# Encoder kernel: reordered start-up loads, half of the softmax sums moved to a GpSimd all-reduce, output weights placed in the hidden-state buffer, new last-tile norm reduction

A Trainium2 kernel in Tile, reviewed for correctness before it was run.

## The reference

~~~python
import jax, jax.numpy as jnp
from jax import lax
import numpy as np
D_MODEL = 1024
BATCH = 1
SEQ = 1024
DEPTH = 1
D_MIX = D_MODEL
GROUP_W = D_MIX // 4
GRID_W = 64
NA_HEADS = 8
NA_HEAD_DIM = GROUP_W // NA_HEADS
NA_ROWS = 8
NA_COLS = 16
CONV_WIDTH = 31
POOL_WINDOWS = (2, 4, 8, 16)
POOL_GROUPS = len(POOL_WINDOWS)
POOL_GROUP_W = GROUP_W // POOL_GROUPS
SGU_HEADS = 4
SGU_HEAD_DIM = GROUP_W // SGU_HEADS
SGU_CHUNK = 128
D_IN = 8 * GROUP_W + D_MIX
RMS_EPS = 1e-6
LN_EPS = 1e-5
kernel_name = "hybrid_parallel_na_conv_pool_sgu_encoder"
def rmsnorm(x, g):
    xf = x.astype(jnp.float32)
    y = xf * lax.rsqrt(jnp.mean(xf * xf, axis=-1, keepdims=True) + RMS_EPS)
    return (y * g.astype(jnp.float32)).astype(x.dtype)
def layernorm(x, g, b):
    xf = x.astype(jnp.float32)
    mu = jnp.mean(xf, axis=-1, keepdims=True)
    var = jnp.mean(jnp.square(xf - mu), axis=-1, keepdims=True)
    y = (xf - mu) * lax.rsqrt(var + LN_EPS)
    return (y * g.astype(jnp.float32) + b.astype(jnp.float32)).astype(x.dtype)
def neighborhood_attention(q, k, v, rpb):
    B, S, _ = q.shape
    rows = S // GRID_W
    kh = min(NA_ROWS, rows)
    kw = NA_COLS
    H, dh = NA_HEADS, NA_HEAD_DIM
    r = jnp.arange(rows)
    row_start = jnp.clip(r - kh // 2, 0, rows - kh)
    row_idx = row_start[:, None] + jnp.arange(kh)[None, :]
    c = jnp.arange(GRID_W)
    col_start = jnp.clip(c - kw // 2, 0, GRID_W - kw)
    col_ok = (c[None, :] >= col_start[:, None]) & (c[None, :] < col_start[:, None] + kw)
    qg = q.reshape(B, rows, GRID_W, H, dh)
    kband = jnp.take(k.reshape(B, rows, GRID_W, H, dh), row_idx, axis=1)
    vband = jnp.take(v.reshape(B, rows, GRID_W, H, dh), row_idx, axis=1)
    s = jnp.einsum('brqhd,brjkhd->bhrqjk', qg, kband).astype(jnp.float32) * (dh ** -0.5)
    dr = row_idx - r[:, None]
    dc = jnp.clip(c[None, :] - c[:, None], -(kw - 1), kw - 1)
    idx_r = (dr + NA_ROWS - 1)[:, None, :, None]
    idx_c = (dc + NA_COLS - 1)[None, :, None, :]
    bias = rpb[:, idx_r, idx_c].astype(jnp.float32)
    s = jnp.where(col_ok[None, None, None, :, None, :], s + bias[None], -jnp.inf)
    p = jax.nn.softmax(s.reshape(B, H, rows, GRID_W, kh * GRID_W), axis=-1)
    p = p.reshape(B, H, rows, GRID_W, kh, GRID_W).astype(v.dtype)
    out = jnp.einsum('bhrqjk,brjkhd->brqhd', p, vband)
    return out.reshape(B, S, H * dh)
def conformer_conv(a, b, dw_w, dw_b, ln_g, ln_b, pw):
    h = a * jax.nn.sigmoid(b)
    h = lax.conv_general_dilated(h, dw_w[:, None, :], window_strides=(1,),
                                 padding=[(CONV_WIDTH // 2, CONV_WIDTH // 2)],
                                 dimension_numbers=('NWC', 'WIO', 'NWC'),
                                 feature_group_count=h.shape[-1]) + dw_b
    h = jax.nn.silu(layernorm(h, ln_g, ln_b))
    return h @ pw
def multiscale_pool(xc, pool_w, pool_scale):
    B, S, _ = xc.shape
    xg = xc.reshape(B, S, POOL_GROUPS, POOL_GROUP_W).astype(jnp.float32)
    csum = jnp.concatenate([jnp.zeros((B, 1, POOL_GROUPS, POOL_GROUP_W), jnp.float32),
                            jnp.cumsum(xg, axis=1)], axis=1)
    t = jnp.arange(S)[:, None]
    w = jnp.array(POOL_WINDOWS, dtype=jnp.int32)[None, :]
    lo = jnp.clip(t - w // 2, 0, S)
    hi = jnp.clip(t - w // 2 + w, 0, S)
    g_idx = jnp.arange(POOL_GROUPS)[None, :]
    win_sum = csum[:, hi, g_idx] - csum[:, lo, g_idx]
    count = (hi - lo).astype(jnp.float32)[None, :, :, None]
    pooled = (win_sum / count - xg).astype(xc.dtype)
    y = jnp.einsum('bsgc,gcd->bsgd', pooled, pool_w).reshape(B, S, GROUP_W)
    return y * pool_scale
def spatial_gating(u, v, ln_g, ln_b, ws, bs):
    B, S, _ = u.shape
    v = layernorm(v, ln_g, ln_b)
    vc = v.reshape(B, S // SGU_CHUNK, SGU_CHUNK, SGU_HEADS, SGU_HEAD_DIM)
    mixed = jnp.einsum('hpq,bnqhd->bnphd', ws, vc) + bs.T[None, None, :, :, None]
    return u * mixed.reshape(B, S, GROUP_W)
def setup_inputs(seed: int = 0) -> dict:
    key = jax.random.key(seed)
    ks = jax.random.split(key, 20)
    f32 = jnp.float32
    nrm = lambda k, shape, s: jax.random.normal(k, shape, f32) * s
    return {
        "x": nrm(ks[0], (BATCH, SEQ, D_MODEL), 1.0),
        "norm_g": 1.0 + nrm(ks[1], (DEPTH, D_MODEL), 0.02),
        "w_in": nrm(ks[2], (DEPTH, D_MODEL, D_IN), D_MODEL ** -0.5),
        "na_rpb": nrm(ks[3], (DEPTH, NA_HEADS, 2 * NA_ROWS - 1, 2 * NA_COLS - 1), 0.1),
        "conv_dw_w": nrm(ks[4], (DEPTH, CONV_WIDTH, GROUP_W), CONV_WIDTH ** -0.5),
        "conv_dw_b": nrm(ks[5], (DEPTH, GROUP_W), 0.02),
        "conv_ln_g": 1.0 + nrm(ks[6], (DEPTH, GROUP_W), 0.02),
        "conv_ln_b": nrm(ks[7], (DEPTH, GROUP_W), 0.02),
        "conv_pw": nrm(ks[8], (DEPTH, GROUP_W, GROUP_W), GROUP_W ** -0.5),
        "pool_w": nrm(ks[9], (DEPTH, POOL_GROUPS, POOL_GROUP_W, POOL_GROUP_W), POOL_GROUP_W ** -0.5),
        "pool_scale": 1.0 + nrm(ks[10], (DEPTH, GROUP_W), 0.02),
        "sgu_ln_g": 1.0 + nrm(ks[11], (DEPTH, GROUP_W), 0.02),
        "sgu_ln_b": nrm(ks[12], (DEPTH, GROUP_W), 0.02),
        "sgu_w": nrm(ks[13], (DEPTH, SGU_HEADS, SGU_CHUNK, SGU_CHUNK), SGU_CHUNK ** -0.5),
        "sgu_b": 1.0 + nrm(ks[14], (DEPTH, SGU_HEADS, SGU_CHUNK), 0.02),
        "w_out": nrm(ks[15], (DEPTH, D_MIX, D_MODEL), D_MIX ** -0.5),
        "final_g": 1.0 + nrm(ks[16], (D_MODEL,), 0.02),
    }
def reference(x, norm_g, w_in, na_rpb, conv_dw_w, conv_dw_b, conv_ln_g, conv_ln_b, conv_pw,
              pool_w, pool_scale, sgu_ln_g, sgu_ln_b, sgu_w, sgu_b, w_out, final_g):
    split_at = [GROUP_W * i for i in range(1, 9)]
    for l in range(DEPTH):
        h = rmsnorm(x, norm_g[l])
        z = h @ w_in[l]
        qa, ka, va, glu_a, glu_b, pool_in, sgu_u, sgu_v, gates = jnp.split(z, split_at, axis=-1)
        y_a = neighborhood_attention(qa, ka, va, na_rpb[l])
        y_b = conformer_conv(glu_a, glu_b, conv_dw_w[l], conv_dw_b[l], conv_ln_g[l], conv_ln_b[l], conv_pw[l])
        y_c = multiscale_pool(pool_in, pool_w[l], pool_scale[l])
        y_d = spatial_gating(jax.nn.gelu(sgu_u), jax.nn.gelu(sgu_v), sgu_ln_g[l], sgu_ln_b[l], sgu_w[l], sgu_b[l])
        y = jnp.concatenate([y_a, y_b, y_c, y_d], axis=-1) * jax.nn.silu(gates)
        x = x + y @ w_out[l]
    return rmsnorm(x, final_g)
_first_inputs = setup_inputs
def setup_inputs(seed=0):
    import zlib
    import numpy as np
    out = dict(_first_inputs(seed))
    spreads = {}
    factors = {'norm_g': 4.372,
     'na_rpb': 30.6,
     'conv_dw_b': 57.344,
     'conv_ln_g': 64.0,
     'conv_ln_b': 64.0,
     'pool_scale': 33.088,
     'sgu_ln_g': 45.603,
     'sgu_ln_b': 45.772,
     'sgu_b': 48.425,
     'final_g': 8.184}
    for name, (base, spread) in spreads.items():
        noise = np.random.default_rng([zlib.crc32(name.encode()), seed]).standard_normal(out[name].shape)
        drawn = base * np.exp(spread * noise) if base else spread * noise
        out[name] = __import__('jax').numpy.asarray(drawn.astype(out[name].dtype))
    for name, factor in factors.items():
        out[name] = (out[name] * factor).astype(out[name].dtype)
    return out
_narrow_inputs = setup_inputs
def setup_inputs(seed=0):
    out = dict(_narrow_inputs(seed))
    wider = {'na_rpb': 7.72,
     'conv_ln_g': 12.0,
     'conv_ln_b': 12.0,
     'pool_scale': 5.72,
     'sgu_ln_g': 5.89,
     'sgu_ln_b': 5.87,
     'sgu_b': 5.92,
     'final_g': 3.22}
    for name, times in wider.items():
        mean = out[name].mean()
        out[name] = (mean + times * (out[name] - mean)).astype(out[name].dtype)
    return out
_drawn_inputs = setup_inputs
def setup_inputs(seed=0):
    import zlib
    import numpy as np
    out = dict(_drawn_inputs(seed))
    spreads = {}
    factors = {}
    for name, (base, spread) in spreads.items():
        noise = np.random.default_rng([zlib.crc32(name.encode()), seed]).standard_normal(out[name].shape)
        drawn = base * np.exp(spread * noise) if base else spread * noise
        out[name] = __import__('jax').numpy.asarray(drawn.astype(out[name].dtype))
    for name, factor in factors.items():
        out[name] = (out[name] * factor).astype(out[name].dtype)
    return out
~~~

## The kernel before

This version passed the check below.

Parts that the change does not touch are left out, as marked.

~~~python
import numpy as np
from contextlib import ExitStack
import concourse.bass as bass
import concourse.tile as tile
from concourse import mybir
from concourse._compat import with_exitstack
F32 = mybir.dt.float32
F32R = mybir.dt.float32r
AF = mybir.ActivationFunctionType
ALU = mybir.AluOpType
AX = mybir.AxisListType
PSUM = bass.MemoryType.PSUM
P = 128
D = 1024
S = 1024
KO = D // P
TT = S // P
GW = 256
HEADS = 8
DH = 32
GRID = 64
ROWS = 16
KH = 8
KW = 16
NR = KH + 4
CONV = 31
HALF = CONV // 2
WINDOWS = (2, 4, 8, 16)
RMS_EPS = 1e-6
LN_EPS = 1e-5
NEG = -2.0 ** 100
PAD = 32
SW = S + 2 * PAD
NSLOT = 10
RAW = 4
FIRST = 2
POOL_LO = (0, 2)
LOADS = "T2 T3 x4 T4 x5 T5 x6 T6 x7 T7 x0 x1 x2 x3"
NWARM = 12
NOW = 9
EARLY0, EARLY1 = 1, 13
ATT0, ATT1, CONV0, CONV1, NORM1 = 18, 37, 4, 21, 33
T_Q, T_K, T_V, T_GA, T_GB, T_PO, T_U, T_SV, T_G = 0, 2, 4, 6, 8, 10, 12, 14, 16
def view(ap, dims):
    return bass.AP(tensor=ap.tensor, offset=ap.offset, ap=[list(ap.ap[0])] + dims)
@with_exitstack
def encoder_kernel(ctx: ExitStack, tc: tile.TileContext, a: dict, out: bass.AP):
    nc = tc.nc
    v, s, g, pe, ld = nc.vector, nc.scalar, nc.gpsimd, nc.tensor, nc.sync
    const = ctx.enter_context(tc.tile_pool(name="const", bufs=1))
    slots = ctx.enter_context(tc.tile_pool(name="slots", bufs=NSLOT))
    wpool = ctx.enter_context(tc.tile_pool(name="wpool", bufs=2))
    dram = ctx.enter_context(tc.tile_pool(name="dram", bufs=1, space=bass.MemoryType.DRAM))
    h_ctx, start_ctx = ExitStack(), ExitStack()
    hpool = h_ctx.enter_context(tc.tile_pool(name="hpool", bufs=1))
    psz = ctx.enter_context(tc.tile_pool(name="psz", bufs=2, space=PSUM))
    pss = ctx.enter_context(tc.tile_pool(name="pss", bufs=1, space=PSUM))
    pso = ctx.enter_context(tc.tile_pool(name="pso", bufs=1, space=PSUM))
    psv = ctx.enter_context(tc.tile_pool(name="psv", bufs=1, space=PSUM))
    psb = ctx.enter_context(tc.tile_pool(name="psb", bufs=1, space=PSUM))
    st = start_ctx.enter_context(tc.tile_pool(name="start", bufs=1))
    stx = start_ctx.enter_context(tc.tile_pool(name="startx", bufs=2))
    def slot(nm, dt=F32):
        return slots.tile([P, SW], dt, name=nm, tag="S")
    def vbank():
        return psv.tile([P, 512], F32, name="pv")
    def zbank():
        return psz.tile([P, 512], F32, name="z_ps", tag="z")
    def bbank():
        return psb.tile([P, 512], F32, name="b_ps", tag="b")
    x_t, xT_t = {}, {}
    bt = const.tile([P, HEADS, 2, NR, KW], F32, name="bt", tag="bt")
    pk = const.tile([P, 1670], F32, name="pk", tag="pk")
    def load_x(t):
        if t < 3:
            x_t[t] = bt.rearrange("p h a r i -> p (h a r i)")[:, t * D:(t + 1) * D]
        elif t == 4:
            x_t[t] = pk[:, 0:D]
        elif t in (6, 7):
            x_t[t] = wpool.tile([P, KO, P], F32, name="wraw").rearrange("p k c -> p (k c)")
        else:
            x_t[t] = st.tile([P, D], F32, name="x_sb", bufs=2)
        ld.dma_start(out=x_t[t], in_=a["x"][t * P:(t + 1) * P, :])
    def load_xT(t, part=0, parts=1):
        if part == 0:
            xT_t[t] = slot("xT_sb")[:, 0:D].rearrange("p (k t) -> p k t", k=KO)
        n = KO // parts
        ks = slice(part * n, part * n + n)
        ld.dma_start(out=xT_t[t][:, ks], in_=a["xT"][t][:, ks])
    wtm = []
    def load_w(n, parts=1):
        raw = (slot("wtm")[:, 0:1024] if n < 2 else st.tile([P, 1024], F32, name="wtm_raw", bufs=2)).rearrange(
            "p (k c) -> p k c", k=2)
        step = 2 // parts
        for k in range(0, 2, step):
            (s if parts == 2 and k == 0 else ld).dma_start(out=raw[:, k:k + step], in_=a["w_tm"][n][:, k:k + step])
        wtm.append((raw, st.tile([P, 2, 512], F32R, name=f"wtm_hi{n}"), st.tile([P, 2, 512], F32R, name=f"wtm_lo{n}")))
    pk_early = const.tile([P, 136], F32, name="pk_early")
    g_sb, ident = pk_early[:, 0:KO], pk_early[:, KO:KO + P]
    load_w(0, 2)
    ld.dma_start(out=pk_early, in_=a["pk_early"])
    load_xT(0, 0, 2)
    load_xT(1, 0, 2)
    load_w(1)
    load_xT(0, 1, 2)
    load_w(2)
    load_xT(1, 1, 2)
    load_w(3)
    for n in LOADS.split():
        (load_xT if n[0] == "T" else load_x)(int(n[1]))
    ones = const.tile([P, P], F32, name="ones")
    v.memset(ones, 1.0)
    warm = const.tile([P, 1], F32, name="warm")
    s.activation(out=warm, in_=ones[:, 0:1], func=AF.Sqrt)
    mean_w = const.tile([P, P], F32, name="mean_w")
# ... lines 116 to 118 left out
    icnt = pk[:, 76:110].rearrange("p (c k) -> p c k", c=2)
    rowm = pk[:, 110:134].rearrange("p (a r) -> p a r", a=2)
    pw = pk[:, 134:646].rearrange("p (c k) -> p c k", c=2)
    ws = pk[:, 646:1158].rearrange("p (h k) -> p h k", h=4)
    bsb = pk[:, 1158:1414].rearrange("p (c k) -> p c k", c=2)
    poolw = pk[:, 1414:1670].rearrange("p (c k) -> p c k", c=2)
    hhi = hpool.tile([P, KO, S], F32R, name="hhi")
    hlo = hpool.tile([P, KO, S], F32R, name="hlo")
    ss = st.tile([P, TT], F32, name="ss")
    eps = st.tile([P, 1], F32, name="eps")
    v.memset(eps, RMS_EPS)
    rstd = st.tile([P, TT], F32, name="rstd")
    va_d = dram.tile([SW, GW], F32, name="va_d")
    zpad = st.tile([2 * PAD, GW], F32, name="zpad")
    v.memset(zpad, 0.0)
    def h_raw(t, ks, e):
        xT = xT_t[t]
        ts = slice(t * P, (t + 1) * P)
        e.tensor_tensor(out=xT[:, ks], in0=xT[:, ks],
                        in1=g_sb[:, ks].unsqueeze(2).broadcast_to([P, ks.stop - ks.start, P]), op=ALU.mult)
        s.activation(out=hhi[:, ks, ts], in_=xT[:, ks], func=AF.Copy)
        v.tensor_tensor(out=hlo[:, ks, ts], in0=xT[:, ks], in1=hhi[:, ks, ts], op=ALU.subtract)
    def h_first(t, ks):
        xT = xT_t[t]
        ts = slice(t * P, (t + 1) * P)
        for k in range(ks.start, ks.stop):
            s.activation(out=hhi[:, k, ts], in_=xT[:, k], func=AF.Copy, scale=g_sb[:, k:k + 1])
            v.scalar_tensor_tensor(out=hlo[:, k, ts], in0=xT[:, k], scalar=g_sb[:, k:k + 1], in1=hhi[:, k, ts],
                                   op0=ALU.mult, op1=ALU.subtract)
    def h_rstd(*tiles):
        for t in tiles:
            s.activation(out=x_t[t], in_=x_t[t], func=AF.Square, accum_out=ss[:, t:t + 1])
        r = slice(tiles[0], tiles[-1] + 1)
        s.activation(out=rstd[:, r], in_=ss[:, r], func=AF.Sqrt, scale=1.0 / D, bias=eps)
        v.reciprocal(out=rstd[:, r], in_=rstd[:, r])
    def h_gain(t):
        g.tensor_tensor(out=xT_t[t], in0=xT_t[t], in1=g_sb.unsqueeze(2).broadcast_to([P, KO, P]), op=ALU.mult)
    def h_norm(t):
        xT = xT_t[t]
        ts = slice(t * P, (t + 1) * P)
        diag = stx.tile([P, P], F32, name="diag")
        v.tensor_scalar(out=diag, in0=ident, scalar1=rstd[:, t:t + 1], scalar2=None, op0=ALU.mult)
        rb = rbank(t)
        pe.matmul(rb, lhsT=ones, rhs=diag, start=True, stop=True)
        if t < FIRST:
            for k in range(KO):
                v.scalar_tensor_tensor(out=xT[:, k], in0=xT[:, k], scalar=g_sb[:, k:k + 1], in1=rb, op0=ALU.mult,
                                       op1=ALU.mult)
        else:
            v.tensor_tensor(out=xT, in0=xT, in1=rb.unsqueeze(1).broadcast_to([P, KO, P]), op=ALU.mult)
        s.activation(out=hhi[:, :, ts], in_=xT, func=AF.Copy)
        (g if t in POOL_LO else v).tensor_tensor(out=hlo[:, :, ts], in0=xT, in1=hhi[:, :, ts], op=ALU.subtract)
    def tm_mm(t, z, c):
        ts = slice(t * P, (t + 1) * P)
        _, hi, lo = wtm[c]
        for n, (ha, wa) in enumerate(((hhi, hi), (hlo, hi), (hhi, lo))):
            for k in range(2):
                pe.matmul(z, lhsT=ha[:, 2 * c + k, ts], rhs=wa[:, k, :], start=(c == 0 and n == 0 and k == 0),
                          stop=(c == 3 and n == 2 and k == 1))
    va_t, vn, vnv = {}, [], []
    def tm_out(t, z):
        if not vn:
            vn.extend(slot("vn") for _ in range(2))
            vnv.extend(w[:, 0:1024].rearrange("p (n c) -> p n c", c=P) for w in vn)
        sc = rstd[:, t:t + 1] if t < RAW else 1.0
        va = stx.tile([P, GW], F32, name="va")
        s.activation(out=va, in_=z[:, 0:GW], func=AF.Copy, scale=sc)
        for c in range(2):
            zc = z[:, GW + c * P:GW + (c + 1) * P]
            if t < RAW:
                v.tensor_scalar(out=vnv[c][:, t, :], in0=zc, scalar1=sc, scalar2=None, op0=ALU.mult)
            else:
                v.tensor_copy(out=vnv[c][:, t, :], in_=zc)
        for r in range(2):
# ... lines 193 to 197 left out
    r_sa = pss.tile([P, 2, 256], F32, name="sa", tag="sa").rearrange("p h x -> p (h x)")
    z34 = pss.tile([P, 2, 512], F32, name="sb", tag="sb")
    zs = [z0, z1, vbank(), z34[:, 0], z34[:, 1], pso.tile([P, 512], F32, name="ac")]
# ... lines 201 to 242 left out
    stat = st.tile([P, TT, 2], F32, name="stat")
    for c in range(2):
        s.activation(out=vn[c][:, 0:S], in_=vn[c][:, 0:S], func=AF.Gelu_apprx_tanh)
    for t in range(TT):
        bn = stx.tile([P, 2, 6], F32, name="bn")
# ... lines 248 to 250 left out
    srs = st.tile([P, TT], F32, name="srs")
# ... lines 252 to 267 left out
    dws = const.tile([P, 2, 16], F32, name="dws")
# ... lines 269 to 271 left out
    at = att_ctx.enter_context(tc.tile_pool(name="att", bufs=2, reuse_waits="tile"))
# ... lines 273 to 284 left out
    def bias_rows():
        s.activation(out=bt[:, :, 1, 4:NR, :], in_=bt[:, :, 0, 4:NR, :], func=AF.Copy)
        for m, rows in ((1, range(4)), (0, range(9, 12))):
            for r in rows:
                s.activation(out=bt[:, :, m, r, :], in_=bt[:, :, 0, r, :], func=AF.Identity, bias=rowm[:, m, r:r + 1])
    def low(lo, raw, hi):
        for w in range(0, 4, 2):
            g.tensor_tensor(out=lo[:, w:w + 2], in0=raw[:, w:w + 2], in1=hi[:, w:w + 2], op=ALU.subtract)
    def prep(n):
        ct = work[n][0]
        wts[ct] = []
        raw = wpool.tile([P, KO, P], F32 if n < NOW else F32R, name="wraw")
# ... lines 297 to 300 left out
        for q in range(2):
            part = raw[:, 4 * q:4 * q + 4]
            if n < NOW:
                hi = wpool.tile([P, 4, P], F32R, name="whi", bufs=3)
                lo = wpool.tile([P, 4, P], F32R, name="wlo", bufs=3)
                s.activation(out=hi, in_=part, func=AF.Copy)
                low(lo, part, hi)
            else:
                hi = part
                lo = wpool.tile([P, 4, P], F32R, name=("whi", "wlo")[q], bufs=3)
# ... lines 311 to 313 left out
    def ktile(h):
        if h not in kbuf:
            kbuf[h] = at.tile([P, SW], F32R, name=f"kst{h}", bufs=1)
        return kbuf[h]
    w_d = {}
    def split_ahead():
        for n in range(NOW, len(work)):
            w_d[n] = [dram.tile([P, KO, P], F32, name=f"w_d{n}_{i}") for i in range(2)]
            raw = at.tile([P, 1280], F32, name="T", bufs=3)[:, 0:D].rearrange("p (k c) -> p k c", k=KO)
# ... lines 323 to 332 left out
    def gemm_bank(ct, b):
        z = pso.tile([P, 512], F32, name="ac") if CONV1 < bank < ATT1 - 1 and bank % 3 == 0 else zbank()
# ... lines 335 to 343 left out
    q_d = dram.tile([2, P, 3, S], F32, name="q_d")
    k_d = dram.tile([2, P, 3, SW], F32, name="k_d")
    o_d = dram.tile([2, 4, 4, 256], F32, name="o_d")
    r_d = dram.tile([2, 4, S], F32, name="r_d")
    def evac_q(hg):
        hi, lo = qkt[hg][0:2]
        def f(b, z):
# ... lines 351 to 357 left out
        return f
    def evac_k(hg):
        hi, lo = qkt[hg][2:4]
        def f(b, z):
# ... lines 362 to 375 left out
    qm_d = dram.tile([P, S], F32, name="qm_d")
    kc_d = dram.tile([32, SW], F32, name="kc_d")
    for dst, name, rows, n in ((qm_d, "qmask", P, S), (kc_d, "kcol", 32, SW)):
        raw = at.tile([P, 1280], F32, name="T", bufs=3)[0:rows, 0:n]
        rnd = at.tile([P, 1280], F32R, name="T", bufs=3)[0:rows, 0:n]
        ld.dma_start(out=raw, in_=a[name])
        s.activation(out=rnd, in_=raw, func=AF.Copy)
        ld.dma_start(out=dst, in_=rnd.bitcast(F32))
    groups = [(hg, b) for hg in range(2) for b in range(4)]
    kst, vk, qst, pts = {}, {}, {}, {}
    def att_loads(gi):
        hg, b = groups[gi]
        vk[gi] = at.tile([P, 4, P], F32, name="vk")
        src = va_d[64 * b:64 * b + P, hg * P:(hg + 1) * P]
        ld.dma_start(out=vk[gi], in_=bass.AP(tensor=src.tensor, offset=src.offset,
                                             ap=[[GW, P], [256 * GW, 4], [1, P]]))
        qst[gi] = at.tile([P, 4, 256], F32R, name="qst")
        src = q_d[hg, 0:DH, 0, b * 256:(b + 1) * 256]
        ld.dma_start(out=qst[gi][0:96].bitcast(F32),
                     in_=bass.AP(tensor=src.tensor, offset=src.offset, ap=[[S, 96], [96 * S, 4], [1, 256]]))
        ld.dma_start(out=qst[gi][96:128].rearrange("p h x -> p (h x)").bitcast(F32), in_=qm_d[32 * b:32 * b + 32])
    def att_keys(hg, h):
        kst[hg, h] = ktile(h)
        ld.dma_start(out=kst[hg, h][0:96].bitcast(F32),
                     in_=k_d[hg, DH * h:DH * h + DH].rearrange("d n x -> (d n) x"))
        if hg == 0:
            ld.dma_start(out=kst[hg, h][96:128].bitcast(F32), in_=kc_d)
    def att_scores(j):
        gi, hp = j // 2, j % 2
        hg, b = groups[gi]
        if b == 0:
            for h in (2 * hp, 2 * hp + 1):
                att_keys(hg, h)
        if hp == 0 and gi not in qst:
            att_loads(gi)
        if hp == 1 and gi + 1 < len(groups) and groups[gi + 1][0] == hg:
            att_loads(gi + 1)
        h0 = 4 * hg + 2 * hp
        mf = bt[:, h0:h0 + 2].rearrange("p h a r i -> p h (a r i)")
        sa = pss.tile([P, 2, 256], F32, name="sa", tag="sa")
        sb = pss.tile([P, 2, 512], F32, name="sb", tag="sb")
        for i in range(2):
            h = 2 * hp + i
            kk, qq = kst[hg, h], qst[gi]
            def keys(kt):
                o = kt * 256 + 64 * b
                return kk[:, o:o + P]
            def qs(r0, r1):
                return qq[:, h, r0 * KW:r1 * KW]
            pe.matmul(sa[:, i, 0:128], lhsT=keys(0), rhs=qs(0, 8), start=True, stop=True)
            pe.matmul(sa[:, i, 128:256], lhsT=keys(3), rhs=qs(8, 16), start=True, stop=True)
            pe.matmul(sb[:, i, 0:192], lhsT=keys(1), rhs=qs(0, 12), start=True, stop=True)
            pe.matmul(sb[:, i, 192:384], lhsT=keys(2), rhs=qs(4, 16), start=True, stop=True)
        T = at.tile([P, 2, 640], F32, name="T", bufs=3)
        v.scalar_tensor_tensor(out=T[:, :, 0:256], in0=sa, scalar=DH ** -0.5, in1=mf[:, :, 64:320],
                               op0=ALU.mult, op1=ALU.add)
        v.scalar_tensor_tensor(out=T[:, :, 256:640], in0=sb[:, :, 0:384], scalar=DH ** -0.5, in1=mf,
                               op0=ALU.mult, op1=ALU.add)
        M = at.tile([P, 2, 256], F32, name="M", bufs=1)
        fold(M, T, ALU.max)
        R = at.tile([P, 2, 256], F32, name="R", bufs=3)
        g.partition_all_reduce(R.rearrange("p h x -> p (h x)"), M.rearrange("p h x -> p (h x)"), P,
                               bass.bass_isa.ReduceOp.max)
        pts[j] = (T, R)
    def att_exp(j):
        T, R = pts[j]
        rp = vbank().rearrange("p (h x) -> p h x", h=2)
        s.activation(out=rp, in_=R, func=AF.Copy)
        v.tensor_tensor(out=T[:, :, 0:256], in0=T[:, :, 0:256], in1=rp, op=ALU.subtract)
        tv = T[:, :, 256:640].rearrange("p h (a x) -> p h a x", a=2)
        v.tensor_tensor(out=tv, in0=tv, in1=view(rp[:, 0, 0:192], [[256, 2], [64, 2], [1, 192]]), op=ALU.subtract)
        s.activation(out=T, in_=T, func=AF.Exp)
        fold(R, T, ALU.add)
    def fold(o, T, op):
        v.tensor_tensor(out=o.rearrange("p h (a x) -> p h a x", a=2),
                        in0=T[:, :, 0:256].rearrange("p h (a x) -> p h a x", a=2),
                        in1=view(T[:, 0, 256:384], [[640, 2], [256, 2], [1, 128]]), op=op)
        mid = o[:, :, 64:192].rearrange("p h (a x) -> p h a x", a=2)
        v.tensor_tensor(out=mid, in0=mid, in1=view(T[:, 0, 448:512], [[640, 2], [-64, 2], [1, 64]]), op=op)
    def att_out(gi):
        hg, b = groups[gi]
        pv = vbank()
        for kt, c0, c1, o0 in ((0, 0, 128, 0), (3, 128, 256, 128), (1, 256, 448, 0), (2, 448, 640, 64)):
            for h in range(4):
                pe.matmul(pv[32 * h:32 * h + 32, o0:o0 + c1 - c0], lhsT=vk[gi][:, kt, 32 * h:32 * h + 32],
                          rhs=pts[2 * gi + h // 2][0][:, h % 2, c0:c1], start=(kt == 0), stop=(kt == 2),
                          skip_group_check=True)
        for h in range(4):
            pe.matmul(pv[32 * h:32 * h + 32, 256:512], lhsT=ones[:, 0:32], rhs=pts[2 * gi + h // 2][1][:, h % 2],
                      start=False, stop=True, skip_group_check=True)
        yw = ya[hg][:, 0:S].rearrange("p (r k c) -> p r k c", k=4, c=KW)
        s.activation(out=yw[:, :, b, :], in_=pv[:, 0:256].rearrange("p (r c) -> p r c", c=KW), func=AF.Copy)
        o = at.tile([P, 512], F32, name="sg")[:, 0:256]
        s.activation(out=o, in_=pv[:, 256:512], func=AF.Copy)
        ld.dma_start(out=o_d[hg, :, b], in_=o[0:P:DH])
        if b < 3:
            return
        den = at.tile([P, 32], F32, name="den", bufs=1)
        rec = at.tile([P, 2, 640], F32, name="T", bufs=3).rearrange("p h x -> p (h x)")[:, 0:S]
        ld.dma_start(out=den, in_=o_d[hg].rearrange("h k (x y) -> (h k x) y", y=32))
        v.reciprocal(out=den, in_=den)
        ld.dma_start(out=r_d[hg].rearrange("h (x y) -> (h x) y", y=32), in_=den)
        for h in range(4):
            ld.dma_start(out=rec[32 * h:32 * h + 32], in_=r_d[hg, h].partition_broadcast(DH))
        for k in range(2):
            rs = slice(8 * k, 8 * k + 8)
            v.tensor_tensor(out=yw[:, rs], in0=yw[:, rs],
                            in1=rec.rearrange("p (k r c) -> p r k c", k=4, c=KW)[:, rs], op=ALU.mult)
    def att_steps():
        n = 2 * len(groups)
        for j in range(n + 2):
            if j >= 3 and j % 2 == 1:
                att_out(j // 2 - 1)
            if j < n:
# ... lines 490 to 493 left out
    def evac_gb(c):
        h = hc[c]
        def f(b, z):
            if b == 0:
                v.memset(h[:, 0:HALF], 0.0)
                v.memset(h[:, HALF + S:2 * HALF + S], 0.0)
            s.activation(out=h[:, HALF + b * 512:HALF + (b + 1) * 512], in_=z, func=AF.Tanh, scale=0.5)
        return f
    def evac_ga(c):
        h = hc[c]
        def f(b, z):
            sl = slice(HALF + b * 512, HALF + (b + 1) * 512)
            v.scalar_tensor_tensor(out=h[:, sl], in0=h[:, sl], scalar=1.0, in1=z, op0=ALU.add, op1=ALU.mult)
        return f
    def conv_steps():
        for c in range(2):
            h, o = hc[c], cc[c]
            he = h.rearrange("p (n e) -> p n e", e=2)
            d0 = at.tile([P, 528], F32, name="d0", bufs=1)
            d1 = at.tile([P, 528], F32, name="d1", bufs=1)
            y0, y1 = o[:, 0:512], o[:, 512:1024]
            ac = pso.tile([P, 512], F32, name="ac")
            def tap(src, w):
                v.scalar_tensor_tensor(out=ac, in0=src, scalar=w, in1=ac, op0=ALU.mult, op1=ALU.add)
            s.activation(out=ac, in_=he[:, 0:512, 1], func=AF.Identity, scale=dws[:, c, 0:1], bias=cvec[:, 0, c:c + 1])
            for j in range(1, 16):
                tap(he[:, j:j + 512, 1], dws[:, c, j:j + 1])
                yield
            s.activation(out=y0, in_=ac, func=AF.Copy)
            v.tensor_tensor(out=d1[:, 0:526], in0=he[:, 1:527, 0], in1=he[:, 0:526, 1], op=ALU.subtract)
            yield
            for j in range(15):
                tap(d1[:, j:j + 512], dw2[:, c, j, 1:2])
                yield
            s.activation(out=y1, in_=ac, func=AF.Copy)
            s.activation(out=ac, in_=y0, func=AF.Copy)
            v.tensor_tensor(out=d0[:, 0:527], in0=he[:, 0:527, 0], in1=he[:, 0:527, 1], op=ALU.subtract)
            yield
            for j in range(16):
                tap(d0[:, j:j + 512], dw2[:, c, j, 0:1])
                yield
            s.activation(out=y0, in_=ac, func=AF.Copy)
    s_d = dram.tile([2, 4, 256], F32, name="s_d")
    def conv_norm():
# ... lines 538 to 554 left out
        o = at.tile([P, 512], F32, name="sg")[:, 0:256]
        s.activation(out=o, in_=var[:, 0:256], func=AF.Copy)
        ld.dma_start(out=s_d[0], in_=o[0:P:32])
        cr = const.tile([P, TT], F32, name="cr")
# ... lines 559 to 601 left out
    yc_d = dram.tile([2, P, S], F32, name="yc_d")
    def evac_p(c):
        x, ta, tb = pt[c]
        def f(b, z):
# ... lines 606 to 611 left out
            W = S + 16
            up, dn = slice(64, 128), slice(0, 64)
            g.tensor_tensor(out=ta[:, 1:W], in0=x[:, 0:W - 1], in1=x[:, 1:W], op=ALU.add)
            if c == 0:
                g.tensor_tensor(out=tb[up, 2:W - 1], in0=ta[up, 1:W - 2], in1=ta[up, 3:W], op=ALU.add)
            else:
                g.tensor_tensor(out=tb[:, 2:W - 1], in0=ta[:, 1:W - 2], in1=ta[:, 3:W], op=ALU.add)
                g.tensor_tensor(out=ta[:, 4:W - 3], in0=tb[:, 2:W - 5], in1=tb[:, 6:W - 1], op=ALU.add)
                g.tensor_tensor(out=tb[up, 8:W - 8], in0=ta[up, 4:W - 12], in1=ta[up, 12:W - 4], op=ALU.add)
            v.tensor_copy(out=tb[dn, 8:8 + S], in_=ta[dn, 8:8 + S])
            g.tensor_tensor(out=tb[:, 8:16], in0=tb[:, 8:16], in1=icnt[:, c, 0:8], op=ALU.mult)
            g.tensor_tensor(out=tb[:, S:8 + S], in0=tb[:, S:8 + S], in1=icnt[:, c, 8:16], op=ALU.mult)
            v.scalar_tensor_tensor(out=tb[:, 8:8 + S], in0=tb[:, 8:8 + S], scalar=icnt[:, c, 16:17], in1=x[:, 8:8 + S],
                                   op0=ALU.mult, op1=ALU.subtract)
            for q in range(2):
                ps = bbank()
                pe.matmul(ps, lhsT=poolw[:, c, :], rhs=tb[:, 8 + q * 512:8 + (q + 1) * 512], start=True, stop=True)
                s.activation(out=x[:, q * 512:(q + 1) * 512], in_=ps, func=AF.Copy, scale=cvec[:, 3, c:c + 1])
            ld.dma_start(out=yc_d[c], in_=x[:, 0:S])
        return f
    y = {0: ya[0], 1: ya[1], 2: yb[0], 3: yb[1], 6: ut[0], 7: ut[1]}
    y.update(yr)
    g1t = []
    def evac_g(kt, early):
        def f(b, z):
            br = y[kt]
            sl = slice(b * 512, (b + 1) * 512)
            if kt == 1 and b == 0:
                g1t.append(at.tile([P, 1280], F32, name="T", bufs=3))
            sg = g1t[0][:, sl] if kt == 1 else at.tile([P, 512], F32, name="sg")
            s.activation(out=sg, in_=z, func=AF.Tanh, scale=0.5)
            if early:
                v.tensor_tensor(out=z, in0=z, in1=br[:, sl], op=ALU.mult)
                v.scalar_tensor_tensor(out=br[:, sl], in0=sg, scalar=1.0, in1=z, op0=ALU.add, op1=ALU.mult)
            else:
                v.scalar_tensor_tensor(out=sg, in0=sg, scalar=1.0, in1=z, op0=ALU.add, op1=ALU.mult)
                if kt != 1:
                    v.tensor_tensor(out=br[:, sl], in0=sg, in1=br[:, sl], op=ALU.mult)
        return f
    work = []
    for c in range(2):
        work += [(T_GB + c, evac_gb(c)), (T_GA + c, evac_ga(c))]
    work += [(T_Q, evac_q(0)), (T_K, evac_k(0)), (T_PO, evac_p(0)), (T_PO + 1, evac_p(1))]
    work += [(T_U, evac_u(0)), (T_U + 1, evac_u(1)), (T_Q + 1, evac_q(1)), (T_K + 1, evac_k(1))]
    work += [(T_G + kt, evac_g(kt, n < 4)) for n, kt in enumerate((6, 7, 4, 5, 0, 2, 3, 1))]
    back = {T_G + kt: (yr[kt], yc_d[kt - 4]) for kt in (4, 5)}
    def done(bank, count, b0, b1):
        return 0 if bank < b0 else -(-count * (min(bank, b1) - b0 + 1) // (b1 - b0 + 1))
    att, conv, norm, ahead = att_steps(), conv_steps(), conv_norm(), split_ahead()
    prep(0)
    bank = 0
    for n, (ct, evac) in enumerate(work):
        if n + 1 < len(work):
            prep(n + 1)
        if n + 2 < len(work) and work[n + 2][0] in back:
            dst, src = back[work[n + 2][0]]
            ld.dma_start(out=dst[:, 0:S], in_=src)
        for b in ((1, 0) if n == 0 else (0, 1)):
            evac(b, gemm_bank(ct, b))
            bank += 1
# ... lines 672 to 678 left out
    for _ in att:
        pass
    for _ in norm:
        pass
    korder = (6, 7, 4, 5, 2, 3, 0, 1)
    yhi, ylo = {}, {}
    def ysplit(kt):
        if kt != 4:
            s.activation(out=yhi[kt], in_=y[kt][:, 0:S], func=AF.Copy)
        v.tensor_tensor(out=ylo[kt], in0=y[kt][:, 0:S], in1=yhi[kt], op=ALU.subtract)
    def wo_pair(j, half, hi, lo):
        raw = (at.tile([P, 4, 256], F32, name="qst").rearrange("p h x -> p (h x)").rearrange("p (q n) -> p q n", q=2)
               if (j, half) == (0, 0) else wpool.tile([P, 2, 512], F32, name="wraw"))
        kt = korder[2 * j]
        ld.dma_start(out=raw, in_=a["w_out"][kt * P:(kt + 2) * P, half * 512:(half + 1) * 512].rearrange(
            "(q p) n -> p q n", p=P))
        for q in range(2):
            s.activation(out=hi[q], in_=raw[:, q], func=AF.Copy)
            (v if (j, half) == (0, 0) else g).tensor_tensor(out=lo[q], in0=raw[:, q], in1=hi[q], op=ALU.subtract)
    def wo_first(j):
        hi = [wpool.tile([P, 512], F32R, name="whi", bufs=3) for _ in range(2)]
        lo = [wpool.tile([P, 512], F32R, name="wlo", bufs=3) for _ in range(2)]
        wo_pair(j, 0, hi, lo)
        return hi, lo
    nxt = wo_first(0)
    yhi[6], ylo[6] = (slot(n, F32R)[:, 0:S] for n in ("yhi", "ylo"))
    bt_y = const.tile([P, 3072], F32R, name="bt_y", tag="bt")
    yhi[7], ylo[7] = bt_y[:, 0:S], bt_y[:, S:2 * S]
    yhi[4] = const.tile([P, 1670], F32R, name="pk_y", tag="pk")[:, 0:S]
    ysplit(6)
    ysplit(7)
    s.activation(out=yhi[4], in_=y[4][:, 0:S], func=AF.Copy)
    v.tensor_tensor(out=y[1][:, 0:S], in0=g1t[0][:, 0:S], in1=y[1][:, 0:S], op=ALU.mult)
    att_ctx.close()
    h_ctx.close()
    late = ctx.enter_context(tc.tile_pool(name="late", bufs=1, reuse_waits="tile"))
    for kt in korder[2:]:
        if kt != 4:
            yhi[kt] = late.tile([P, S], F32R, name=f"yhi{kt}")
        ylo[kt] = late.tile([P, S], F32R, name=f"ylo{kt}")
    fs = const.tile([P, TT, 4], F32, name="fs")
    fg = late.tile([P, D], F32, name="fg")
    wh = [late.tile([P, 2, 512], F32R, name="wh", bufs=4) for _ in range(4)]
    wl = [late.tile([P, 2, 512], F32R, name="wl", bufs=4) for _ in range(4)]
    def out_banks():
        sa = pss.tile([P, 2, 256], F32, name="sa", tag="sa").rearrange("p h x -> p (h x)")
        sb = pss.tile([P, 2, 512], F32, name="sb", tag="sb")
        pv = pso.tile([P, 512], F32, name="ac")
        return [sa, sb[:, 0], sb[:, 1], pv, bbank(), vbank()] + [zbank() for _ in range(2)]
    acc = out_banks()
    for j in range(4):
        whi, wlo = nxt
        if j < 3:
            nxt = wo_first(j + 1)
            for q in range(2):
                ysplit(korder[2 * j + 2 + q])
        parts = ((yhi, whi), (yhi, wlo), (ylo, whi))
        if j == 0:
            order = [(q, t, n) for ts in (range(6), range(6, 8)) for q in range(2) for t in ts for n in range(3)]
        elif j == 1:
            order = [(0, t, n) for t in range(8) for n in range(2)] + [(0, t, 2) for t in range(8)]
            order += [(1, t, n) for t in range(8) for n in range(3)]
        else:
            order = [(q, t, n) for q in range(2) for t in range(8) for n in range(3)]
        for q, t, n in order:
            y_, w_ = parts[n]
            pe.matmul(acc[t], lhsT=y_[korder[2 * j + q]][:, t * P:(t + 1) * P], rhs=w_[q],
                      start=(j == 0 and q == 0 and n == 0), stop=(j == 3 and q == 1 and n == 2))
    ld.dma_start(out=fg, in_=a["final_g"].partition_broadcast(P))
    for j in range(4):
        wo_pair(j, 1, [wh[j][:, q] for q in range(2)], [wl[j][:, q] for q in range(2)])
    def add_x(t, r, z, c0, c1, f):
        v.scalar_tensor_tensor(out=r[:, c0:c1], in0=z, scalar=0.5, in1=r[:, c0:c1], op0=ALU.mult, op1=ALU.add)
        jk = late.tile([P, 512], F32, name="jk", bufs=2)
        s.activation(out=jk[:, 0:c1 - c0], in_=r[:, c0:c1], func=AF.Square, accum_out=f)
    res = []
    for t in range(TT):
        r = slot("res")[:, 0:D]
        ld.dma_start(out=r, in_=a["x"][t * P:(t + 1) * P, :])
        f = fs[:, t, 0:1]
        add_x(t, r, acc[t], 0, 512, f)
        v.tensor_scalar(out=f, in0=f, scalar1=1.0 / D, scalar2=RMS_EPS, op0=ALU.mult, op1=ALU.add)
        v.tensor_tensor(out=r[:, 0:512], in0=r[:, 0:512], in1=fg[:, 0:512], op=ALU.mult)
        res.append(r)
    banks = out_banks()
    for t in range(TT):
        ts = slice(t * P, (t + 1) * P)
        r, o = res[t], banks[t]
        cuts = ((0, 512),) if t < TT - 1 else ((0, 256), (256, 512))
        f = fs[:, t, 0:1]
        for i, (c0, c1) in enumerate(cuts):
            if i == 1:
                o = bbank()
            for j in range(4):
                for q in range(2):
                    kt = korder[2 * j + q]
                    for n, (y_, w_) in enumerate(((yhi, wh), (yhi, wl), (ylo, wh))):
                        pe.matmul(o[:, c0:c1], lhsT=y_[kt][:, ts], rhs=w_[j][:, q, c0:c1],
                                  start=(j == 0 and q == 0 and n == 0), stop=(j == 3 and q == 1 and n == 2))
            add_x(t, r, o[:, c0:c1], 512 + c0, 512 + c1, fs[:, t, 1 + i:2 + i])
            v.tensor_scalar(out=fs[:, t, 3:4], in0=fs[:, t, 1 + i:2 + i], scalar1=1.0 / D, scalar2=f, op0=ALU.mult,
                            op1=ALU.add)
            f = fs[:, t, 3:4]
        s.activation(out=f, in_=f, func=AF.Sqrt)
        v.reciprocal(out=f, in_=f)
        s.activation(out=r[:, 0:512], in_=r[:, 0:512], func=AF.Copy, scale=f)
        v.scalar_tensor_tensor(out=r[:, 512:1024], in0=r[:, 512:1024], scalar=f, in1=fg[:, 512:1024], op0=ALU.mult,
                               op1=ALU.mult)
        for half in range(2):
            sl = slice(half * 512, (half + 1) * 512)
            (s if half == 0 and t == TT - 1 else ld).dma_start(out=out[t * P:(t + 1) * P, sl], in_=r[:, sl])
def _constants():
    p = np.arange(P)
    jr = (p // 8) % 4
    ident = np.eye(P, dtype=np.float32)
    rp = np.arange(NR)
    dr = jr[:, None] - (rp[None, :] - 4)
# ... lines 796 to 805 left out
    for q in range(P):
        for c in range(2):
# ... lines 808 to 811 left out
            icnt[q, c, 16] = 1.0 / w
    return dict(ident=ident, rowm=rowm, kcol=kcol.astype(np.float32), qmask=qmask.reshape(P, S),
                icnt=icnt)
def layout(inputs):
    f = {k: np.asarray(x) for k, x in inputs.items()}
    x = f["x"][0]
    def per_ch(t):
        return t.reshape(2, P).T
    w_in = f["w_in"][0]
    w_tm = np.concatenate([w_in[:, 512:768], w_in[:, 1792:2048]], 1)
    a = dict(
        x=x,
        w_tm=w_tm.reshape(4, 2, P, 512).transpose(0, 2, 1, 3),
        xT=x.T.reshape(KO, P, TT, P).transpose(2, 1, 0, 3),
        w_in=w_in.reshape(KO, P, 24, P).transpose(2, 1, 0, 3),
        w_out=f["w_out"][0],
        final_g=f["final_g"],
# ... lines 829 to 836 left out
    dw = np.zeros((P, 2, CONV + 1), np.float32)
    dw[:, :, 0:CONV] = f["conv_dw_w"][0].T.reshape(2, P, CONV).transpose(1, 0, 2)
    pw = f["conv_pw"][0].reshape(2, P, GW).transpose(1, 0, 2)
    ws = f["sgu_w"][0].transpose(2, 0, 1)
    bsb = np.broadcast_to(f["sgu_b"][0].reshape(2, 2, 1, P).transpose(1, 2, 0, 3), (2, 64, 2, P))
    poolw = np.zeros((2, 64, 2, 2, 64), np.float32)
    for j in range(4):
        poolw[j % 2, :, j // 2, j % 2, :] = f["pool_w"][0][j]
    def pack(*ts):
        return np.concatenate([np.asarray(t).reshape(P, -1) for t in ts], 1)
    a["pk_early"] = pack(f["norm_g"][0].reshape(KO, P).T, k["ident"])
    a["bias"] = bias.transpose(1, 2, 3, 0, 4, 5).reshape(P, HEADS, NR, KW)
    a["pk"] = pack(cvec, dw, k["icnt"], k["rowm"], pw, ws, bsb, poolw)
    a["qmask"], a["kcol"] = k["qmask"], k["kcol"]
    return {k: np.ascontiguousarray(t) for k, t in a.items()}
def kernel(**inputs):
    import concourse.bacc as _bacc
# ... lines 854 to 856 left out
    for name, t in layout(inputs).items():
        arrays[f"in_{name}_dram"] = t
        aps[name] = nc.dram_tensor(f"in_{name}_dram", t.shape, mybir.dt.from_np(t.dtype), kind="ExternalInput").ap()
    o = nc.dram_tensor("out_0_dram", (S, D), F32, kind="ExternalOutput").ap()
    with tile.TileContext(nc, schedule_with_timeline_sim=True) as tc:
        encoder_kernel(tc, aps, o)
    r = _run(nc, [arrays], core_ids=[0])
    return r.results[0]["out_0_dram"].reshape(1, S, D)
~~~

## The change

The start-up loads are cut into quarters, with the norm gain and the identity as separate tensors, so the first matmuls can begin sooner. For the second head group the softmax denominators come from a GpSimd `partition_all_reduce` and go straight to DRAM, which takes four matmuls and an evacuation off each `att_out`. The second-half output weights reuse the slot of `hhi` instead of a new pool, so most of the `ysplit` work can start earlier. The last row cut squares and sums on VectorE in one instruction, seeded with the earlier partial mean.

~~~diff
--- before.py
+++ after.py
@@ -35,11 +35,12 @@
 RAW = 4
 FIRST = 2
 POOL_LO = (0, 2)
 LOADS = "T2 T3 x4 T4 x5 T5 x6 T6 x7 T7 x0 x1 x2 x3"
-NWARM = 12
+NWARM = 9
 NOW = 9
 EARLY0, EARLY1 = 1, 13
+SUMS = 4
 ATT0, ATT1, CONV0, CONV1, NORM1 = 18, 37, 4, 21, 33
 T_Q, T_K, T_V, T_GA, T_GB, T_PO, T_U, T_SV, T_G = 0, 2, 4, 6, 8, 10, 12, 14, 16
 def view(ap, dims):
     return bass.AP(tensor=ap.tensor, offset=ap.offset, ap=[list(ap.ap[0])] + dims)
@@ -50,10 +51,10 @@
     const = ctx.enter_context(tc.tile_pool(name="const", bufs=1))
     slots = ctx.enter_context(tc.tile_pool(name="slots", bufs=NSLOT))
     wpool = ctx.enter_context(tc.tile_pool(name="wpool", bufs=2))
     dram = ctx.enter_context(tc.tile_pool(name="dram", bufs=1, space=bass.MemoryType.DRAM))
-    h_ctx, start_ctx = ExitStack(), ExitStack()
-    hpool = h_ctx.enter_context(tc.tile_pool(name="hpool", bufs=1))
+    start_ctx = ExitStack()
+    hpool = ctx.enter_context(tc.tile_pool(name="hpool", bufs=1))
     psz = ctx.enter_context(tc.tile_pool(name="psz", bufs=2, space=PSUM))
     pss = ctx.enter_context(tc.tile_pool(name="pss", bufs=1, space=PSUM))
     pso = ctx.enter_context(tc.tile_pool(name="pso", bufs=1, space=PSUM))
     psv = ctx.enter_context(tc.tile_pool(name="psv", bufs=1, space=PSUM))
@@ -80,33 +81,33 @@
             x_t[t] = wpool.tile([P, KO, P], F32, name="wraw").rearrange("p k c -> p (k c)")
         else:
             x_t[t] = st.tile([P, D], F32, name="x_sb", bufs=2)
         ld.dma_start(out=x_t[t], in_=a["x"][t * P:(t + 1) * P, :])
-    def load_xT(t, part=0, parts=1):
+    def load_xT(t, part=0, parts=1, q=ld):
         if part == 0:
             xT_t[t] = slot("xT_sb")[:, 0:D].rearrange("p (k t) -> p k t", k=KO)
         n = KO // parts
         ks = slice(part * n, part * n + n)
-        ld.dma_start(out=xT_t[t][:, ks], in_=a["xT"][t][:, ks])
+        q.dma_start(out=xT_t[t][:, ks], in_=a["xT"][t][:, ks])
     wtm = []
     def load_w(n, parts=1):
         raw = (slot("wtm")[:, 0:1024] if n < 2 else st.tile([P, 1024], F32, name="wtm_raw", bufs=2)).rearrange(
             "p (k c) -> p k c", k=2)
         step = 2 // parts
         for k in range(0, 2, step):
-            (s if parts == 2 and k == 0 else ld).dma_start(out=raw[:, k:k + step], in_=a["w_tm"][n][:, k:k + step])
+            (s if parts == 2 and k == 1 else ld).dma_start(out=raw[:, k:k + step], in_=a["w_tm"][n][:, k:k + step])
         wtm.append((raw, st.tile([P, 2, 512], F32R, name=f"wtm_hi{n}"), st.tile([P, 2, 512], F32R, name=f"wtm_lo{n}")))
-    pk_early = const.tile([P, 136], F32, name="pk_early")
-    g_sb, ident = pk_early[:, 0:KO], pk_early[:, KO:KO + P]
+    g_sb = const.tile([P, KO], F32, name="g_sb")
+    ident = const.tile([P, P], F32, name="ident")
+    s.dma_start(out=g_sb, in_=a["g"])
+    load_xT(0, 0, 4)
     load_w(0, 2)
-    ld.dma_start(out=pk_early, in_=a["pk_early"])
-    load_xT(0, 0, 2)
-    load_xT(1, 0, 2)
-    load_w(1)
-    load_xT(0, 1, 2)
-    load_w(2)
-    load_xT(1, 1, 2)
-    load_w(3)
+    load_xT(1, 0, 4)
+    for c in range(1, 4):
+        load_xT(0, c, 4)
+        load_w(c)
+        load_xT(1, c, 4)
+    ld.dma_start(out=ident, in_=a["ident"])
     for n in LOADS.split():
         (load_xT if n[0] == "T" else load_x)(int(n[1]))
     ones = const.tile([P, P], F32, name="ones")
     v.memset(ones, 1.0)
@@ -121,9 +122,9 @@
     pw = pk[:, 134:646].rearrange("p (c k) -> p c k", c=2)
     ws = pk[:, 646:1158].rearrange("p (h k) -> p h k", h=4)
     bsb = pk[:, 1158:1414].rearrange("p (c k) -> p c k", c=2)
     poolw = pk[:, 1414:1670].rearrange("p (c k) -> p c k", c=2)
-    hhi = hpool.tile([P, KO, S], F32R, name="hhi")
+    hhi = hpool.tile([P, KO, S], F32R, name="hhi", tag="hhi")
     hlo = hpool.tile([P, KO, S], F32R, name="hlo")
     ss = st.tile([P, TT], F32, name="ss")
     eps = st.tile([P, 1], F32, name="eps")
     v.memset(eps, RMS_EPS)
@@ -445,8 +446,16 @@
         tv = T[:, :, 256:640].rearrange("p h (a x) -> p h a x", a=2)
         v.tensor_tensor(out=tv, in0=tv, in1=view(rp[:, 0, 0:192], [[256, 2], [64, 2], [1, 192]]), op=ALU.subtract)
         s.activation(out=T, in_=T, func=AF.Exp)
         fold(R, T, ALU.add)
+        if j // 2 < SUMS:
+            return
+        hg, b = groups[j // 2]
+        sums = at.tile([P, 2, 256], F32, name="R", bufs=3)
+        g.partition_all_reduce(sums.rearrange("p h x -> p (h x)"), R.rearrange("p h x -> p (h x)"), P,
+                               bass.bass_isa.ReduceOp.add)
+        h0 = 2 * (j % 2)
+        ld.dma_start(out=o_d[hg, h0:h0 + 2, b].unsqueeze(0), in_=sums[0:1])
     def fold(o, T, op):
         v.tensor_tensor(out=o.rearrange("p h (a x) -> p h a x", a=2),
                         in0=T[:, :, 0:256].rearrange("p h (a x) -> p h a x", a=2),
                         in1=view(T[:, 0, 256:384], [[640, 2], [256, 2], [1, 128]]), op=op)
@@ -459,16 +468,17 @@
             for h in range(4):
                 pe.matmul(pv[32 * h:32 * h + 32, o0:o0 + c1 - c0], lhsT=vk[gi][:, kt, 32 * h:32 * h + 32],
                           rhs=pts[2 * gi + h // 2][0][:, h % 2, c0:c1], start=(kt == 0), stop=(kt == 2),
                           skip_group_check=True)
-        for h in range(4):
+        for h in range(4) if gi < SUMS else ():
             pe.matmul(pv[32 * h:32 * h + 32, 256:512], lhsT=ones[:, 0:32], rhs=pts[2 * gi + h // 2][1][:, h % 2],
                       start=False, stop=True, skip_group_check=True)
         yw = ya[hg][:, 0:S].rearrange("p (r k c) -> p r k c", k=4, c=KW)
         s.activation(out=yw[:, :, b, :], in_=pv[:, 0:256].rearrange("p (r c) -> p r c", c=KW), func=AF.Copy)
-        o = at.tile([P, 512], F32, name="sg")[:, 0:256]
-        s.activation(out=o, in_=pv[:, 256:512], func=AF.Copy)
-        ld.dma_start(out=o_d[hg, :, b], in_=o[0:P:DH])
+        if gi < SUMS:
+            o = at.tile([P, 512], F32, name="sg")[:, 0:256]
+            s.activation(out=o, in_=pv[:, 256:512], func=AF.Copy)
+            ld.dma_start(out=o_d[hg, :, b], in_=o[0:P:DH])
         if b < 3:
             return
         den = at.tile([P, 32], F32, name="den", bufs=1)
         rec = at.tile([P, 2, 640], F32, name="T", bufs=3).rearrange("p h x -> p (h x)")[:, 0:S]
@@ -681,12 +691,12 @@
     for _ in norm:
         pass
     korder = (6, 7, 4, 5, 2, 3, 0, 1)
     yhi, ylo = {}, {}
-    def ysplit(kt):
+    def ysplit(kt, e=v):
         if kt != 4:
             s.activation(out=yhi[kt], in_=y[kt][:, 0:S], func=AF.Copy)
-        v.tensor_tensor(out=ylo[kt], in0=y[kt][:, 0:S], in1=yhi[kt], op=ALU.subtract)
+        e.tensor_tensor(out=ylo[kt], in0=y[kt][:, 0:S], in1=yhi[kt], op=ALU.subtract)
     def wo_pair(j, half, hi, lo):
         raw = (at.tile([P, 4, 256], F32, name="qst").rearrange("p h x -> p (h x)").rearrange("p (q n) -> p q n", q=2)
                if (j, half) == (0, 0) else wpool.tile([P, 2, 512], F32, name="wraw"))
         kt = korder[2 * j]
@@ -709,36 +719,35 @@
     ysplit(7)
     s.activation(out=yhi[4], in_=y[4][:, 0:S], func=AF.Copy)
     v.tensor_tensor(out=y[1][:, 0:S], in0=g1t[0][:, 0:S], in1=y[1][:, 0:S], op=ALU.mult)
     att_ctx.close()
-    h_ctx.close()
     late = ctx.enter_context(tc.tile_pool(name="late", bufs=1, reuse_waits="tile"))
-    for kt in korder[2:]:
+    fg = late.tile([P, D], F32, name="fg")
+    jks = [late.tile([P, 512], F32, name=f"jk{i}") for i in range(2)]
+    for kt in korder[:1:-1]:
         if kt != 4:
             yhi[kt] = late.tile([P, S], F32R, name=f"yhi{kt}")
         ylo[kt] = late.tile([P, S], F32R, name=f"ylo{kt}")
     fs = const.tile([P, TT, 4], F32, name="fs")
-    fg = late.tile([P, D], F32, name="fg")
-    wh = [late.tile([P, 2, 512], F32R, name="wh", bufs=4) for _ in range(4)]
-    wl = [late.tile([P, 2, 512], F32R, name="wl", bufs=4) for _ in range(4)]
+    w_y = hpool.tile([P, KO, S], F32R, name="w_y", tag="hhi").rearrange("p k (q n) -> p k q n", q=2)
+    wh, wl = [w_y[:, j] for j in range(4)], [w_y[:, 4 + j] for j in range(4)]
     def out_banks():
         sa = pss.tile([P, 2, 256], F32, name="sa", tag="sa").rearrange("p h x -> p (h x)")
         sb = pss.tile([P, 2, 512], F32, name="sb", tag="sb")
         pv = pso.tile([P, 512], F32, name="ac")
         return [sa, sb[:, 0], sb[:, 1], pv, bbank(), vbank()] + [zbank() for _ in range(2)]
+    for kt in korder[2:6]:
+        ysplit(kt, g if kt in (4, 5) else v)
     acc = out_banks()
     for j in range(4):
         whi, wlo = nxt
         if j < 3:
             nxt = wo_first(j + 1)
-            for q in range(2):
-                ysplit(korder[2 * j + 2 + q])
+            for kt in korder[2 * j + 2:2 * j + 4] if j == 2 else ():
+                ysplit(kt)
         parts = ((yhi, whi), (yhi, wlo), (ylo, whi))
         if j == 0:
             order = [(q, t, n) for ts in (range(6), range(6, 8)) for q in range(2) for t in ts for n in range(3)]
-        elif j == 1:
-            order = [(0, t, n) for t in range(8) for n in range(2)] + [(0, t, 2) for t in range(8)]
-            order += [(1, t, n) for t in range(8) for n in range(3)]
         else:
             order = [(q, t, n) for q in range(2) for t in range(8) for n in range(3)]
         for q, t, n in order:
             y_, w_ = parts[n]
@@ -746,11 +755,13 @@
                       start=(j == 0 and q == 0 and n == 0), stop=(j == 3 and q == 1 and n == 2))
     ld.dma_start(out=fg, in_=a["final_g"].partition_broadcast(P))
     for j in range(4):
         wo_pair(j, 1, [wh[j][:, q] for q in range(2)], [wl[j][:, q] for q in range(2)])
+    jn = [0]
     def add_x(t, r, z, c0, c1, f):
+        jn[0] += 1
         v.scalar_tensor_tensor(out=r[:, c0:c1], in0=z, scalar=0.5, in1=r[:, c0:c1], op0=ALU.mult, op1=ALU.add)
-        jk = late.tile([P, 512], F32, name="jk", bufs=2)
+        jk = jks[jn[0] % 2]
         s.activation(out=jk[:, 0:c1 - c0], in_=r[:, c0:c1], func=AF.Square, accum_out=f)
     res = []
     for t in range(TT):
         r = slot("res")[:, 0:D]
@@ -774,12 +785,20 @@
                     kt = korder[2 * j + q]
                     for n, (y_, w_) in enumerate(((yhi, wh), (yhi, wl), (ylo, wh))):
                         pe.matmul(o[:, c0:c1], lhsT=y_[kt][:, ts], rhs=w_[j][:, q, c0:c1],
                                   start=(j == 0 and q == 0 and n == 0), stop=(j == 3 and q == 1 and n == 2))
-            add_x(t, r, o[:, c0:c1], 512 + c0, 512 + c1, fs[:, t, 1 + i:2 + i])
-            v.tensor_scalar(out=fs[:, t, 3:4], in0=fs[:, t, 1 + i:2 + i], scalar1=1.0 / D, scalar2=f, op0=ALU.mult,
-                            op1=ALU.add)
-            f = fs[:, t, 3:4]
+            if i == 0:
+                add_x(t, r, o[:, c0:c1], 512 + c0, 512 + c1, fs[:, t, 1:2])
+                v.tensor_scalar(out=fs[:, t, 3:4], in0=fs[:, t, 1:2], scalar1=1.0 / D, scalar2=f, op0=ALU.mult,
+                                op1=ALU.add)
+                f = fs[:, t, 3:4]
+            else:
+                rc = r[:, 512 + c0:512 + c1]
+                v.scalar_tensor_tensor(out=rc, in0=o[:, c0:c1], scalar=0.5, in1=rc, op0=ALU.mult, op1=ALU.add)
+                jk = jks[jn[0] % 2]
+                v.tensor_tensor_reduce(out=jk[:, 0:c1 - c0], in0=rc, in1=rc, scale=1.0 / D, scalar=f, op0=ALU.mult,
+                                       op1=ALU.add, accum_out=fs[:, t, 2:3])
+                f = fs[:, t, 2:3]
         s.activation(out=f, in_=f, func=AF.Sqrt)
         v.reciprocal(out=f, in_=f)
         s.activation(out=r[:, 0:512], in_=r[:, 0:512], func=AF.Copy, scale=f)
         v.scalar_tensor_tensor(out=r[:, 512:1024], in0=r[:, 512:1024], scalar=f, in1=fg[:, 512:1024], op0=ALU.mult,
@@ -843,9 +862,9 @@
     for j in range(4):
         poolw[j % 2, :, j // 2, j % 2, :] = f["pool_w"][0][j]
     def pack(*ts):
         return np.concatenate([np.asarray(t).reshape(P, -1) for t in ts], 1)
-    a["pk_early"] = pack(f["norm_g"][0].reshape(KO, P).T, k["ident"])
+    a["g"], a["ident"] = f["norm_g"][0].reshape(KO, P).T, k["ident"]
     a["bias"] = bias.transpose(1, 2, 3, 0, 4, 5).reshape(P, HEADS, NR, KW)
     a["pk"] = pack(cvec, dw, k["icnt"], k["rowm"], pw, ws, bsb, poolw)
     a["qmask"], a["kcol"] = k["qmask"], k["kcol"]
     return {k: np.ascontiguousarray(t) for k, t in a.items()}
~~~

## The check

The check is the build for the chip, then a run in the instruction-level simulator with its race detector on. The run must end, and the outputs must be finite and agree with the reference within bounds. The ways it can end:

A. it passes
B. a data race: two accesses to the same memory (SBUF, PSUM or DRAM) that nothing orders, a PSUM bank conflict among them
C. a semaphore race: a wait that different increments can meet, or an increment or clear that is not ordered with a wait and can change what the wait sees
D. deadlock or hang: instructions wait on each other for ever, whether the build finds the cycle, the simulator stops, or the run times out
E. NaN or inf turns up in an output or on the way
F. wrong values: finite, but they differ from the reference by more than the check allows
G. a read of memory that was never written or still holds another tile's data, or an access out of bounds
H. the build refuses the kernel: no space, an operand or instruction that the hardware rules do not allow, or a check of the builder such as low-precision accumulation
I. the chip stops the program with an error

## The review, before the run

**Slots of tag "R" (3 buffers).** This is the first doubtful place, because `sums = at.tile([P, 2, 256], F32, name="R", bufs=3)` joins the tag of the max tiles.
- Up to j=8 the live tiles are R6, R7 and R8.
- At j=9 `att_out(3)` still reads R6 and R7, since gi=3 is below `SUMS`, and then frees both. R9 and sums8 take those two slots while R8 is live, which makes three.
- R10 takes R8's slot once the add-reduce has read it. sums9 takes sums8's slot after its DMA, with R9 and R10 live, which is three again.
- The pattern repeats to sums15, and each wait is on earlier work.
- A strict rotation would give sums9 the slot of R9, its own input, and would deadlock. Slots come from a free pool at first write, so this does not arise.

**Denominators.**
- `R` holds the fold of the four key tiles. The ones-matmul summed it over 128 partitions, and the add-reduce does the same and leaves the sum on every partition.
- `sums[0:1]` is [1, 2, 256] and `o_d[hg, h0:h0 + 2, b].unsqueeze(0)` is [1, 2, 256]. With `h0 = 2 * (j % 2)`, the head order matches the old `o[0:P:DH]`.
- `j // 2 < SUMS` in `att_exp` and `gi < SUMS` in `att_out` select the same groups, so each `o_d` block is written exactly once. The `den` load follows the writes through the DRAM tile.
- With the ones-matmuls gone, columns 256:512 of `pv` are neither written nor read for gi≥4. The `start=(kt == 0)` logic for columns 0:256 is unchanged.

**`w_y` in the slot of `hhi`.**
- Size and dtype are identical ([P, 8, 1024] F32R).
- Every reader of `hhi` precedes the `tile()` call. The first write is ScalarE's copy in `wo_pair(0, 1, ...)`, which waits for the release. GpSimd's `lo` write reads ScalarE's `hi`, so it is ordered behind the same wait.
- `w_y[:, j]` and `w_y[:, 4 + j]` are disjoint [P, 2, 512] views. All eight are fully written before the second-half matmuls.

**Space.**
- `late` now sits above `hpool`. It needs fg 4 KiB, two jk tiles 4 KiB, five yhi 20 KiB and six ylo 24 KiB, which is 52 KiB.
- The visible `att` tags in the same region already come to about 60 KiB, so the peak does not grow.
- `g_sb` plus `ident` is 544 bytes, the size of `pk_early`.

**`ysplit` coverage.**
- 6 and 7 are done early, then `korder[2:6]` = 4, 5, 2, 3. 0 and 1 follow at j=2, before the j=3 matmuls.
- `korder[:1:-1]` allocates 1, 0, 3, 2, 5, 4, so nothing is missing.
- The GpSimd subtracts touch SBUF only and use the dtypes that `low` already mixes.

**Start-up loads.**
- `parts=4` gives n=2. Part 0 and c=1..3 cover all eight k blocks for both row tiles.
- The slot count is unchanged: eight xT and two wtm make ten.
- `load_w(0, 2)` loads both halves, on two queues. `a["g"]` is [128, 8] and contiguous after `ascontiguousarray`.

**jk reuse.** `jks` alternates two ordinary tiles. The last VectorE write to the tile ScalarE just wrote is a tracked write-after-write.

**PSUM in the output stage.** `out_banks` is untouched. The new j=1 matmul order still starts accumulation only at j=0, q=0, n=0.

**Least trusted place: `v.tensor_tensor_reduce(... scale=1.0 / D, scalar=f ... accum_out=fs[:, t, 2:3])`.**
- It is new to this kernel and passes a per-partition operand as `scalar`.
- If the result is `scalar` plus the sum of `in0*in1*scale`, it gives f + Σrc²/1024. Here f already holds eps, the first 512 columns and columns 512:768, so the value is exact.
- A different meaning, or a refusal of an operand there, would spoil the last 128 rows or stop the build. No visible line settles this, but the argument names fit the intended reading.

A 80%, B 2%, C 1%, D 5%, E 1%, F 4%, G 1%, H 5%, I 1%.

Forecast: A

## The result

The version passed the check. It also gave the right result on a Trainium2 chip.

## Which parts matter

Each of these was run through the same check:

- the change without its part at lines 449 to 470 (from `def fold(o, T, op):`) of the kernel before: passed the check

## Why

The version passed, and it also gave the right result on a chip. The change without its part at lines 449 to 470, the GpSimd sums, passed the check too. So the old and the new softmax sums both work beside the rest of the change.

**Slots of tag "R".** With three buffers, the new `sums` tile joins the max tiles.
- `att_out` runs at odd j with index `j // 2 - 1`, so at j=9 it handles group 3. That is the last group whose ones-matmuls read `R`. It frees R6 and R7.
- R9 and the sums of step 8 take those two slots while R8 is still being read, which makes three.
- R10 then needs R8's slot. The add-reduce that frees it stands earlier in the code.
- The sums of step 9 need the slot of the sums of step 8, whose only reader is the earlier DMA into `o_d`.
- Every holder stands before its waiter, and neither needs the waiter.

This count places `att_exp(j)` one trip after `att_scores(j)`; that call is among the lines left out. What keeps the last reader of each slot ahead of its waiter in the code is that `R` for groups 4 to 7 has no reader after the reduce, because `for h in range(4) if gi < SUMS else ():` drops the matmuls. Had they stayed, R8 and R9 would live until `att_out(4)` at j=11. R10 would then have only the slot of the step 8 sums, and the step 9 sums would have none until `att_out(4)`, which stands later in the code, had run. `att_out(4)` does not read the sums, so whether the scheduler would move it ahead or the build would report a deadlock is open (not run).

**Denominators.** `R` holds per-partition sums after `fold(R, T, ALU.add)`, and the add-reduce over P partitions gives what the ones-matmul gave. `h0 = 2 * (j % 2)` matches the pair of heads that `att_scores` used for that j. The guards `j // 2 < SUMS` and `gi < SUMS` split the eight groups exactly, so each part of `o_d` is written once (for groups 4 to 7 by two DMAs of two heads each). A guard that skipped a group in both places would leave a block that the `den` load reads unwritten. Keeping the evacuation of `pv[:, 256:512]` without its matmuls would read columns that this `pv` never wrote (neither run).

**PSUM accumulation.** The dropped matmuls all carried `start=False`, so no clearing of bits went with them. The `start=(kt == 0)` matmul of each head still opens its own 32-partition quadrant.

**`w_y` in the slot of `hhi`.** Shape, dtype and tag agree, and every GEMM that reads `hhi` stands earlier in the code. The first write, ScalarE's copy in `wo_pair`, waits for the release. `w_y[:, j]` and `w_y[:, 4 + j]` cover the eight k blocks without overlap. Using `j` for both would put the low parts over the high parts and give wrong values (not run).

**Last row cut.** `f` already holds eps and the mean contributions of columns 0:512 and 512:768. The instruction is meant to add the sum of `rc*rc/D` to it. The result fits the reading that `scalar` seeds the sum. Had the seed been ignored, the last 128 rows would be normalised by about a quarter of their mean square, roughly a factor of two too large.

**Space and coverage.** `late` needs 52 KiB, and the visible `att` tiles come to about 60 KiB. `ysplit` runs for 6 and 7, then 4, 5, 2, 3, then 0 and 1 at j=2, before the j=3 matmuls read them.

**Not settled.** No run isolates the weight buffer, the load order, `NWARM` or the new reduction. Whether the change is faster is not shown.

## On a chip

A VectorE hazard that bears on the new reduction is named in the Trainium skill (VectorE: DVE Perf Modes): a `[P,1]` statistic used as the next instruction's scalar is read stale on trn2 without a semaphore or an intervening instruction. Here, in code order, one `scalar_tensor_tensor` stands between the `tensor_scalar` that writes `f` and the reduction that reads it, and semaphores are generated for such dependencies. The chip run gave the right result; other inputs and further runs are not shown.

## The review in hindsight

The forecast was right. The deciding step was the count of live tiles under tag "R", with the remark that a strict rotation "would give sums9 the slot of R9, its own input, and would deadlock". It closed that with the rule that slots come from a free pool at first write.

One real flaw is that the count gives trip numbers, such as R9 and sums8 at j=9, without saying that the `att_exp` call is in lines left out. The conclusion holds, but that step was an inference and should have been marked.

The review was fair about `tensor_tensor_reduce`. It named it the least trusted place, worked out that `f + Σrc²/1024` is the exact value, and said that no visible line settled the operand's meaning. The result agrees with the reading it preferred.

## What to carry to other kernels

When a new tile joins an existing tag, list the live tiles trip by trip and name the last reader of each; check that no holder of a slot needs work that stands after the waiter. When work moves from one engine to another for only some trips, check that the two guards split the trips exactly and that the old readers of the unwritten columns are gone. When a buffer is reused across phases, check shape, dtype, the last reader in code order and that the new views are disjoint.
